# A change to a kernel

A Trainium2 kernel in raw Bass. Each change is traced through the code before it is run; then its result is given, and at the end why.

## The inputs

From the reference program:

~~~python
D_MODEL = 1024
BATCH = 1
SEQ = 512
DEPTH = 1
HEAD_DIM = 64
NSA_HEADS = 8
NSA_KV = 2
NSA_REP = NSA_HEADS // NSA_KV
RWKV_HEADS = 8
NSA_WIDTH = NSA_HEADS * HEAD_DIM
RWKV_WIDTH = RWKV_HEADS * HEAD_DIM
MIX_WIDTH = NSA_WIDTH + RWKV_WIDTH
KV_WIDTH = NSA_KV * HEAD_DIM
ROPE_DIM = HEAD_DIM // 4
ROPE_THETA = 500000.0
CMP_BLOCK = 32
CMP_STRIDE = 16
CMP_HIDDEN = 256
SEL_BLOCK = 64
SEL_TOPK = 8
WINDOW = 512
Q_BLOCK = 128
DECAY_RANK = 64
ICLR_RANK = 64
RWKV_SHIFT_WIDTH = 3 * RWKV_WIDTH + DECAY_RANK + ICLR_RANK
IN_SIZES = (NSA_WIDTH, KV_WIDTH, KV_WIDTH, KV_WIDTH, KV_WIDTH, KV_WIDTH, KV_WIDTH,
            3 * NSA_HEADS, NSA_WIDTH, RWKV_SHIFT_WIDTH, RWKV_WIDTH)
IN_WIDTH = sum(IN_SIZES)
SCALE = HEAD_DIM ** -0.5
RMS_EPS = 1e-6
GN_EPS = 64e-5
NEG_INF = -1e30
FORCE_BONUS = 1e3
DEPTH_2 = 2
CHUNK = 64
N_MIXERS = 2
MEM_LEN = 256
MEM_WIDTH = D_MODEL // 4
MEM_HEADS = 4
MEM_HEAD_DIM = MEM_WIDTH // MEM_HEADS
TOKEN_WIDTH = D_MODEL - MEM_WIDTH
GLA_HEADS = 4
def setup_inputs(seed=0):
    out = dict(first_inputs(seed))
    for name, value in second_inputs(seed + 1).items():
        if name != "x":
            out[name + "_2"] = value
    return out
def setup_inputs(seed=0):
    import zlib
    import numpy as np
    out = dict(_drawn_inputs(seed))
    spreads = {}
    factors = {'cmp_pos_k': 8.0,
     'decay_up': 8.0,
     'k_k': 3.784,
     'gn_b': 2.672,
     'mem_norm_2': 8.0,
     'gla_gate_b_2': 3.416,
     'gla_out_norm_2': 13.524,
     'mem_qk_norm_2': 8.0,
     'conv_b_2': 2.84}
    for name, (base, spread) in spreads.items():
        noise = np.random.default_rng([zlib.crc32(name.encode()), seed]).standard_normal(out[name].shape)
        drawn = base * np.exp(spread * noise) if base else spread * noise
        out[name] = __import__('jax').numpy.asarray(drawn.astype(out[name].dtype))
    for name, factor in factors.items():
        out[name] = (out[name] * factor).astype(out[name].dtype)
    return out
~~~

## The kernel

This version passes the check below. Parts that the changes do not touch are left out, as marked.

~~~python
import math
from contextlib import ExitStack
from dataclasses import dataclass
import numpy as np
import concourse.bass as bass
from concourse import mybir
F32 = mybir.dt.float32
F32R = mybir.dt.float32r
ACT = mybir.ActivationFunctionType
ALU = mybir.AluOpType
AX = mybir.AxisListType
P = 128
T = 512
TT = T // P
# ... lines 15 to 17 left out
HD = 64
# ... lines 19 to 27 left out
CH = 64
NCH = T // CH
# ... lines 30 to 32 left out
TW = 768
DH = 6
GH, GK, GV = 4, 96, 192
# ... lines 36 to 50 left out
    def sb(self, name, shape, dt=F32):
        return self.stack.enter_context(self.nc.sbuf_tensor(f"{self.tag}_{name}", shape, dt))
# ... lines 53 to 58 left out
class Shelf:
    def __init__(self, nc, tag, at):
        self.nc, self.tag, self.at = nc, tag, at
    def sb(self, name, shape, dt=F32):
        self.at = -(-self.at // 32) * 32
        t = self.nc.alloc_sbuf_tensor_at(f"{self.tag}_{name}", shape, dt, offset=self.at)
        self.at += 4 * math.prod(shape[1:])
        assert self.at <= TOP, (self.tag, name, self.at)
        return t
    def over(self, tag, at):
        return Shelf(self.nc, tag, at)
# ... lines 70 to 73 left out
def ticks(program, n):
    for _ in range(n):
        next(program, None)
# ... lines 77 to 80 left out
def weave(plan, dense, side):
    for what in plan:
        next(dense if what else side, None)
    for rest in (dense, side):
        for _ in rest:
            pass
def laid(plan, dense, side):
    for what in plan:
        next(dense if what else side, None)
# ... lines 90 to 92 left out
class Ring:
# ... lines 94 to 104 left out
    def load(self, sp, upto):
        for n in range(self.loaded, min(upto + 1, len(self.tiles), self.limit)):
            if n >= RAWS:
                sp.wait_ge(self.s_lo, n - RAWS + 1)
            sp.dma_start(self.raw[:, n % RAWS, :], self.tiles[n]).then_inc(self.s_in[n % RAWS], 16)
            self.loaded = n + 1
    def round(self, dve, upto):
        for n in range(self.rounded, min(upto + 1, len(self.tiles), self.limit)):
            dve.wait_ge(self.s_in[n % RAWS], 16 * (n // RAWS) + 16)
            if n >= SLOTS:
                dve.wait_ge(self.s_mm, n - SLOTS + 1)
            self.nc.vector.tensor_copy(self.hi[:, n % SLOTS, :], self.raw[:, n % RAWS, :]).then_inc(self.s_hi, 1)
            self.rounded = n + 1
    def rest(self, pool, upto):
        for n in range(self.rested, min(upto + 1, len(self.tiles), self.limit)):
            pool.wait_ge(self.s_hi, n + 1)
            self.nc.gpsimd.tensor_tensor(self.lo[:, n % SLOTS, :], self.raw[:, n % RAWS, :],
                                         self.hi[:, n % SLOTS, :].bitcast(F32), ALU.subtract).then_inc(self.s_lo, 1)
            self.rested = n + 1
# ... lines 124 to 136 left out
class Gained:
    signals = ("sq", "nhi", "nlo", "sum", "ss", "ln", "rstd", "ct", "col")
# ... lines 139 to 153 left out
    def scalar(self, act):
# ... lines 155 to 157 left out
        for j in range(KD):
# ... lines 159 to 162 left out
            nc.scalar.activation(self.hi[:, j, :], self.x[:, j, :], ACT.Copy, scale=self.gain[:, j:j + 1]
# ... lines 164 to 174 left out
        if self.col is not None:
            act.wait_ge(self.s_ct, self.cols + 1)
            nc.scalar.activation(self.col[:, :], self.col_bank, ACT.Copy).then_inc(self.s_col, 1)
# ... lines 178 to 220 left out
class Rows:
    def __init__(self, nc, s_stop, i, ring, n0, tiles, banks, src, order, ready, x, outs, s_x, done=0):
        self.done = done
        self.nc, self.ring, self.n0, self.tiles, self.banks = nc, ring, n0, tiles, banks
        self.src, self.order, self.ready, self.x, self.outs, self.s_x = src, order, ready, x, outs, s_x
# ... lines 226 to 248 left out
    def vector(self, dve, before):
        work = before()
        for i in range(self.done, self.tiles):
            for q in range(4):
                if q == 0:
                    self.ring.round(dve, self.n0 + i + 3)
                else:
                    next(work, None)
                yield
    def scalar(self, act, before):
        work = before()
        for q in range(4 * (self.tiles - self.done)):
            if q % 4:
                next(work, None)
            yield
    def gpsimd(self, pool):
        for i in range(self.done, self.tiles):
            self.ring.rest(pool, self.n0 + i + 3)
            for q in range(4):
                yield
    def sync(self, sp):
        for i in range(self.done, self.tiles):
            self.ring.load(sp, self.n0 + i + 6)
# ... lines 272 to 288 left out
        self.nc, self.ring, self.n0, self.banks, self.src, self.ready, self.free = nc, ring, n0, banks, src, ready, free
# ... lines 290 to 302 left out
class PassedRows:
    def __init__(self, nc, s_stop, i, ring, n0, banks, src, order, ready, x, s_x, free):
        self.nc, self.ring, self.n0, self.banks, self.src, self.order = nc, ring, n0, banks, src, order
        self.ready, self.x, self.s_x, self.s_stop, self.stop0, self.free = ready, x, s_x, s_stop, 3 * i, free
    def one(self, pe, half, pos, kk, b):
        mm = product(self.nc, self.banks[half][b][:, :], self.ring.outputs(self.n0 + pos, kk % 2, b), self.src(self.order[kk]),
                     kk == 0, kk == KD - 1)
# ... lines 310 to 313 left out
    def whole(self, pe, half, pos, i, first=None):
        pe.wait_ge(self.ring.s_lo, self.n0 + pos + 1)
        for kk in (2 * i, 2 * i + 1):
            self.ready(pe, self.order[kk])
            for b in range(4):
                if kk == 0 and first:
                    first(pe, b)
                self.one(pe, half, pos, kk, b)
                if b % 2:
                    yield
    def tensor(self, pe, first):
# ... lines 325 to 328 left out
        for i in range(3):
            pe.wait_ge(self.ring.s_lo, self.n0 + 3 + i + 1)
            for kk in (2 * i, 2 * i + 1):
                for b in (0, 1):
                    self.one(pe, 1, 3 + i, kk, b)
                yield
        for b in (2, 3):
            pe.wait_ge(*self.free[b])
            for i in range(3):
                for kk in (2 * i, 2 * i + 1):
                    self.one(pe, 1, 3 + i, kk, b)
# ... lines 340 to 343 left out
        at = {0: 3, 4: 4, 8: 5, 12: 6, 22: 7, 23: 8, 24: 9, 28: 10}
        for q in range(32):
            yield q, at.get(q)
    def vector(self, dve, before):
        work = before()
        for q, p in self.steps():
            if q >= 28:
                self.add(dve, 0, q - 28)
            if p is not None:
                self.ring.round(dve, self.n0 + p)
            elif q < 12:
                next(work, None)
            yield
    def scalar(self, act, before):
        work = before()
        for q in range(32):
            if q % 4:
                next(work, None)
            yield
    def gpsimd(self, pool):
        for q, p in self.steps():
            if p is not None:
                self.ring.rest(pool, self.n0 + p)
            yield
    def sync(self, sp):
        for q, p in self.steps():
            if p is not None:
                self.ring.load(sp, self.n0 + p + 3)
# ... lines 372 to 388 left out
class FeedForward:
    signals = ("tp", "sc", "c0", "c1", "cv", "sg", "m", "mh", "ml")
    def __init__(self, nc, signals, s_stop, i, k, ring, n_up, n_down, norm, banks, x, s_x, taps, shelf):
        self.nc, self.k, self.i, self.ring, self.n_up, self.norm, self.banks, self.x = nc, k, i, ring, n_up, norm, banks, x
# ... lines 393 to 402 left out
    def sync(self, sp):
        for j in range(FT):
            for q in range(8):
# ... lines 406 to 409 left out
                if q % 4 == 0 and j + q != 4:
                    self.ring.load(sp, self.n_up + 2 * j + q // 4 + 6)
                yield
        for i in range(FT):
            self.ring.load(sp, self.n_up + 2 * FT + i + 6)
# ... lines 415 to 417 left out
        nc, ring, norm = self.nc, self.ring, self.norm
# ... lines 419 to 474 left out
    def vector(self, dve, before):
        ring = self.ring
        for j in range(FT + 1):
            work = self.conv(dve, j - 1) if j else before()
            n = self.n_up + 2 * j
            for q in range(8):
                if q % 4 == 0 and j + q != 4:
                    ring.round(dve, n + q // 4 + 3)
                if q or not j:
                    next(work, None)
                yield
        for i in range(2, FT):
            ring.round(dve, self.n_up + 2 * FT + i + 3)
# ... lines 488 to 492 left out
    def scalar(self, act):
# ... lines 494 to 496 left out
        for j in range(FT):
# ... lines 498 to 512 left out
            nc.scalar.activation(self.m_hi[:, j, :], self.m[:, :], ACT.Copy).then_inc(self.s_mh, 1)
# ... lines 514 to 518 left out
    def gpsimd(self, pool):
        ring = self.ring
        for j in range(FT + 1):
            for q in range(8):
                if q % 4 == 0 and j + q != 4:
                    ring.rest(pool, self.n_up + 2 * j + q // 4 + 3)
# ... lines 525 to 529 left out
        for i in range(2, FT):
            ring.rest(pool, self.n_up + 2 * FT + i + 3)
# ... lines 532 to 534 left out
CT_G, CT_Q, CT_KC, CT_VC, CT_KS, CT_KW, CT_GN, CT_TILES = 0, 4, 8, 9, 10, 11, 12, 16
HALVES = [slice(64 * q, 64 * q + 64) for q in range(2)]
class LayerOneMemory:
    def __init__(self, nc, c, spare):
        a, b, top = c.ring_at, c.hi_at, c.sq_at
        self.other = [t[:, :, :].rearrange("p a c -> p (a c)") for t in spare]
        at = lambda tag, where, name, shape: Shelf(nc, f"l1{tag}", where).sb(name, shape)
        self.ct = at("c", top, "ct", [P, CT_TILES, T])
        self.sq, self.eg = at("q", top, "sq", [P, 2, T]), at("e", top, "eg", [P, 4, T])
        self.sw = at("w", top + 2048 * CT_GN, "sw", [P, TT, 512])
        self.vt = at("c", top + 32768, "vt", [P, TT, 256])
# ... lines 546 to 548 left out
        self.kv = at("k", r + 2048 * RT_WA, "kv", [P, 4, NCH, CH])
# ... lines 550 to 557 left out
        f = Shelf(nc, "l1f", x)
# ... lines 559 to 562 left out
        self.plain = at("n", x, "plain", [P, CMP_H])
        self.en, self.vtok = at("f", x + 8192, "en", [P, 4, T]), at("n", x + 8192, "vtok", [P, 4, NCH, CH])
        self.pos = at("p", x + 16384, "pos", [P, 2, CMP_B // 2])
        s = Shelf(nc, "l1c", x + 16384)
        self.amx, self.ars, self.g_end = s.sb("amx", [P, 64]), s.sb("ars", [P, 64]), s.sb("gend", [P, 4, NCH])
        self.mean, self.var = s.sb("mean", [P, 32]), s.sb("var", [P, 32])
        self.abk = at("b", b, "abk", [P, 4, 4, NCH, CH])
        self.w1k = at("n", b + 16384, "w1", [P, 4, 4, CMP_H])
        s = Shelf(nc, "l1a", a)
# ... lines 572 to 578 stand in the diff
        self.gt, self.gates = s.sb("gt", [24, T]), s.sb("gates", [P, TT, 24])
        self.mask_add, self.mask = s.sb("maskadd", [P, TT, 32]), s.sb("mask", [P, TT, 32])
        self.mx, self.rs = s.sb("mx", [P, 32]), s.sb("rs", [P, 32])
        self.kc = s.sb("kc", [P, 2 * CMP_N])
# ... lines 583 to 589 stand in the diff
        self.z, self.y = at("z", a + 36864, "z", [P, 4, NCH, CH]), at("y", a + 36864, "y", [P, 4, NCH, CH])
    def kr(self, rows, i, cs):
        return self.rt[rows, i:i + 5:4, cs]
class Sparse:
    jobs = [CT_KS, CT_KW, CT_Q, CT_Q + 1, CT_Q + 2, CT_Q + 3]
    order = [("inputs", 0, 0), ("inputs", 1, 0), ("hidden", 0, 0), ("rope", 0, 0), ("hidden", 0, 1), ("rope", 1, 0)]
    order += [("hidden", 0, 2), ("gates", 0, 0), ("hidden", 0, 3), ("plain", 0, 0), ("lift", 0, 0), ("keys", 0, 0)]
    order += [("values", 0, 0), ("scores", 0, 0), ("scores", 1, 0), ("rope", 2, 0), ("softmax", 0, 0),
              ("rope", 3, 0), ("turn", 0, 0), ("rope", 4, 0), ("turn", 1, 0), ("rope", 5, 0), ("read", 0, 0), ("read", 1, 0)]
# ... lines 599 to 602 left out
    def __init__(self, nc, k, m, banks, hi, lo, projected, values):
# ... lines 604 to 614 left out
        (self.s_as, self.s_am, self.s_amx, self.s_ae, self.s_at, self.s_apt, self.s_ao, self.s_ar, self.s_ac, self.s_sg,
# ... lines 616 to 618 left out
    def begin(self, sp):
# ... lines 620 to 622 left out
        for kv, t0 in ((0, CT_KC), (1, CT_VC)):
            sp.dma_start(m.other[kv][0:64, :], m.ct[64:128, t0, :]).then_inc(self.i_other[kv], 16)
            sp.dma_start(m.other[kv][64:128, :], m.ct[0:64, t0, :]).then_inc(self.i_other[kv], 16)
# ... lines 626 to 631 left out
        for kv, i in ((0, 0), (1, 0), (0, 1), (1, 1), (0, 2), (1, 2), (0, 3)):
            self.load(sp, kv, i)
# ... lines 634 to 637 left out
    def load(self, sp, kv, i):
        c = slice(4 * i, 4 * i + 4)
        sp.dma_start(self.weights_of(kv, i), self.k["w1v" if kv else "w1k"][:, c, :]).then_inc(self.i_w1[i], 16)
# ... lines 641 to 643 left out
    def sync(self, sp):
        for what, n, i in self.order:
            if what == "hidden" and i == 0:
                sp.wait_ge(self.s_h, 1)
                self.load(sp, 1, 3)
            yield
    def gpsimd(self, pool):
        nc, m = self.nc, self.m
        for what, n, i in self.order:
            if what == "inputs" and n == 0:
                pool.wait_ge(*self.projected)
                nc.gpsimd.memset(m.xp[:, :, 2 * CMP_N:HD, :], 0.0).then_inc(self.s_pad, 1)
# ... lines 656 to 661 left out
            if what == "mix":
                pool.wait_ge(self.s_mhi, n + 1)
                nc.gpsimd.tensor_tensor(self.lo[:, n, :], m.ct[:, CT_GN + n, :], self.hi[:, n, :].bitcast(F32), ALU.subtract
                                        ).then_inc(self.s_mlo, 1)
            yield
    def tensor(self, pe):
        nc, m, k, b = self.nc, self.m, self.k, self.b
        for what, n, i in self.order:
            if what == "rope":
# ... lines 671 to 679 left out
                nc.tensor.matmul(b[2 + n % 2][:, :], lhsT=m.swap[:, :], rhs=m.ct[:, self.jobs[n], :], start=True, stop=True
# ... lines 681 to 703 left out
            if what == "values":
                pe.wait_ge(self.s_hid, 1)
                pe.wait_ge(self.s_gate, 1)
                for j in range(4):
                    for g in range(2):
                        for ht in range(2):
                            mm = nc.tensor.matmul(b[3][32 * j:32 * j + CMP_N, HD * g:HD * g + HD],
                                                  lhsT=m.hid[:, 1, ht, g * CMP_N:g * CMP_N + CMP_N], rhs=m.w2[:, 1, ht, 0:HD],
                                                  start=(ht == 0), stop=(ht == 1))
                mm.then_inc(self.s_kv, 1)
            if what == "scores" and n == 0:
                pe.wait_ge(self.s_kc, 1)
                pe.wait_ge(self.s_hid, 1)
                for h in range(4):
                    for t in range(TT):
                        c = (4 * h + t) * 32
                        for q, rows in enumerate(HALVES):
                            mm = nc.tensor.matmul(b[q][:, c:c + CMP_N], lhsT=m.ct[rows, CT_Q + h, t * P:t * P + P],
# ... lines 722 to 730 left out
            if what == "read" and n == 0:
                pe.wait_ge(self.s_pt, 2)
                pe.wait_ge(self.s_t2, 6)
                for h in range(8):
                    for t in range(TT):
                        rows = slice(32 * t, 32 * t + 32)
                        mm = nc.tensor.matmul(b[t][:, HD * h:HD * h + HD], lhsT=m.pt[rows, h, :], rhs=m.vc[rows, h // 4, :],
# ... lines 738 to 761 left out
    def unit(self, pe, n):
        nc, m, b, N = self.nc, self.m, self.b, 64
        if n < N and n % 2 == 0:
# ... lines 765 to 771 left out
            for q, rows in enumerate(HALVES):
                mm = nc.tensor.matmul(b[q][:, 0:P * (t + 1)], lhsT=m.ct[rows, CT_Q + h, t * P:t * P + P],
                                      rhs=m.ct[rows, CT_KW if kind else CT_KS, 0:P * (t + 1)], start=True, stop=True)
            mm.then_inc(self.s_as, 1)
        u = n - 2
        if 0 <= u < N:
            h, t, kind = self.units[u]
            pe.wait_ge(self.s_ae, u + 1)
            if u >= 1:
                pe.wait_ge(self.s_apt, u)
            for j in range(t + 1):
                mm = nc.tensor.transpose(b[2][:, P * j:P * j + P], m.pr[:, u % 4, P * j:P * j + P], self.k["ident"][:, :])
            mm.then_inc(self.s_at, 1)
        u = n - 3
        if 0 <= u < N:
            h, t, kind = self.units[u]
            pe.wait_ge(self.s_apt, u + 1)
            if u >= 1:
# ... lines 790 to 796 stand in the diff
        nc, m, b, N = self.nc, self.m, self.b, 64
        for what, n, i in self.order:
            if what == "gates":
                act.wait_ge(*self.projected)
                nc.scalar.activation(m.gt[:, :], m.rt[0:24, RT_GL, :], ACT.Sigmoid).then_inc(self.s_gs, 1)
                nc.scalar.activation(m.ct[:, CT_GN:CT_GN + 4, :], m.ct[:, CT_GN:CT_GN + 4, :], ACT.Silu).then_inc(self.s_sg, 1)
            if what == "plain":
                act.wait_ge(self.s_h, 4)
                act.wait_ge(self.s_rot, 2)
                nc.scalar.activation(m.plain[:, :], b[0][:, 0:CMP_H], ACT.Copy).then_inc(self.s_plain, 1)
# ... lines 807 to 809 left out
                                     b[0][:, CMP_H:2 * CMP_H].rearrange("p (a v c) -> p a v c", a=2, v=2)[:, :, :, 0:2 * CMP_N],
                                     ACT.Silu).then_inc(self.s_hid, 1)
            if what == "softmax":
                act.wait_ge(self.s_d, 4)
                nc.scalar.activation(m.sc[:, :, 0:CMP_N], m.sc[:, :, 0:CMP_N], ACT.Exp).then_inc(self.s_e, 1)
            if what == "unit":
                u = n - 2
                if 0 <= u < N:
                    w = P * (self.units[u][1] + 1)
# ... lines 819 to 825 stand in the diff
                    if n >= 4:
                        act.wait_ge(self.s_at, n - 3)
                    nc.scalar.activation(m.pr[:, n % 4, 0:w], b[n % 2][:, 0:w], ACT.Exp, bias=m.amx[:, n:n + 1],
                                         accum_out=m.ars[:, n:n + 1]).then_inc(self.s_ae, 1)
            if what == "turn":
                act.wait_ge(self.s_tr, n + 1)
                nc.scalar.activation(m.pt[:, 4 * n:4 * n + 4, :], self.b[2 + n][:, :].rearrange("p (h q) -> p h q", h=4), ACT.Copy
                                     ).then_inc(self.s_pt, 1)
            if what == "mix":
# ... lines 835 to 837 left out
                nc.scalar.activation(self.hi[:, n, :], m.ct[:, CT_GN + n, :], ACT.Copy).then_inc(self.s_mhi, 1)
            yield
    def vector(self, dve):
        for what, n, i in self.order:
# ... lines 842 to 869 left out
            if what == "read":
                dve.wait_ge(self.s_o, 1)
                for t in range(2 * n, 2 * n + 2):
                    self.nc.vector.tensor_tensor(
                        self.m.o[:, t, :, :], self.b[t][:, :].rearrange("p (h d) -> p h d", d=HD),
                        self.m.rs[:, :].rearrange("p (h t) -> p h t", t=TT)[:, :, t].unsqueeze(2).broadcast_to([P, 8, HD]),
# ... lines 876 to 878 left out
            if what == "mix":
                dve.wait_ge(self.s_mt, n + 1)
                dve.wait_ge(self.s_sg, 1)
                g = self.m.ct[:, CT_GN + n, :]
# ... lines 883 to 892 left out
    def rotate(self, pool, n):
        nc, m, x = self.nc, self.m, self.m.ct[:, self.jobs[n], :]
# ... lines 895 to 905 left out
    def inputs(self, dve, cross):
# ... lines 907 to 910 left out
        for kv in range(2):
            if cross:
                dve.wait_ge(self.i_other[kv], 32)
            for half, rows in enumerate(HALVES):
                g = 1 - half if cross else half
                src = m.other[kv][rows, :] if cross else m.ct[rows, CT_KC + kv, :]
# ... lines 917 to 947 left out
    def weights(self, dve, n):
# ... lines 949 to 960 left out
        if 0 <= u < N:
# ... lines 962 to 972 left out
            nc.vector.scalar_tensor_tensor(out=m.o[:, t, h, :], in0=b[3][:, 0:HD], scalar=m.ars[:, u:u + 1],
                                           in1=m.o[:, t, h, :], op0=ALU.mult, op1=ALU.add).then_inc(self.s_ac, 1)
class Recurrent:
    order = [("low", 0, 0)] + [("decays", i, 0) for i in range(4)] + [("rates", i, 0) for i in range(4)]
# ... lines 977 to 981 left out
    early = len(order)
# ... lines 983 to 988 left out
    for c in range(NCH):
# ... lines 990 to 997 left out
    def __init__(self, nc, k, m, col, banks, hi, lo, sparse, s_in, projected):
# ... lines 999 to 1008 left out
        (self.s_pre, self.s_prec, self.s_as, self.s_rhs, self.s_pu, self.s_u, self.s_ds, self.s_s1, self.s_tmp, self.s_st,
         self.s_y, self.s_yc) = sems(nc, "rs", "pre", "prec", "as", "rhs", "pu", "u", "ds", "s1", "tmp", "st", "y", "yc")
# ... lines 1011 to 1025 left out
    def gpsimd(self, pool):
        m = self.m
        for what, n, i in self.order:
# ... lines 1029 to 1043 left out
            if what == "as" and n < NCH - 1:
# ... lines 1045 to 1047 left out
                self.nc.gpsimd.tensor_tensor(m.s1[:, :, :], m.s[:, n % 2, :, :], m.kv[:, :, n, :], ALU.add
                                             ).then_inc(self.s_s1, 1)
            if what == "out":
                pool.wait_ge(self.s_mhi, n + 1)
                self.nc.gpsimd.tensor_tensor(self.lo[:, 4 + n, :], m.ct[:, CT_G + n, :], self.hi[:, 4 + n, :].bitcast(F32),
                                             ALU.subtract).then_inc(self.s_mlo, 1)
            yield
    def tensor(self, pe):
        nc, m, k, b = self.nc, self.m, self.k, self.b
        wa = m.rt[:, RT_WA, :]
        for what, n, i in self.order:
# ... lines 1059 to 1149 left out
            if what == "out":
                pe.wait_ge(self.s_sc, n + 1)
                for c in range(NCH):
# ... lines 1153 to 1157 left out
    def turn(self, pe, n):
# ... lines 1159 to 1164 left out
        for c in range(NCH):
# ... lines 1166 to 1171 left out
        which, i, c0 = n // 8, n // 2 % 4, 4 * (n % 2)
# ... lines 1173 to 1184 left out
    def level_g(self, pe, n):
# ... lines 1186 to 1196 left out
        for c in range(NCH):
# ... lines 1198 to 1202 left out
    def level_d(self, pe, n):
# ... lines 1204 to 1209 left out
        for c in range(NCH):
# ... lines 1211 to 1215 left out
        for c in range(NCH):
# ... lines 1217 to 1220 left out
    def step(self, pe, n):
# ... lines 1222 to 1228 left out
        for c in range(NCH):
# ... lines 1230 to 1233 left out
    def pre(self, pe, n):
        m, which, i = self.m, n // 4, n % 4
# ... lines 1236 to 1240 left out
        for c in range(NCH):
# ... lines 1242 to 1245 left out
        mm.then_inc(self.s_pre, 1)
    def scalar(self, act):
        nc, m, b, col = self.nc, self.m, self.b, self.col
        for what, n, i in self.order:
# ... lines 1250 to 1274 left out
            if what == "turn":
# ... lines 1276 to 1279 left out
                nc.scalar.activation(out[:, n % 4, :, :], b[n % 2][:, :].rearrange("p (c t) -> p c t", t=CH), ACT.Copy
                                     ).then_inc(self.s_tc, 1)
            if what == "pair" and n >= 8:
# ... lines 1283 to 1285 left out
                nc.scalar.activation(self.keyed(n - 8), b[2 + n % 2][:, :].rearrange("p (c a t) -> p c a t", c=4, a=2), ACT.Copy
                                     ).then_inc(self.s_pa, 1)
            if what == "level" and n < 4 * self.levels:
# ... lines 1289 to 1294 left out
                nc.scalar.activation(out, b[n % 2][:, :].rearrange("p (c t) -> p c t", t=CH), ACT.Copy
                                     ).then_inc(self.s_gc, 1)
            if what == "u":
# ... lines 1298 to 1300 left out
                nc.scalar.activation(m.u[:, n % 2, :, :], b[1][:, 0:4 * CH].rearrange("p (i t) -> p i t", t=CH), ACT.Copy
                                     ).then_inc(self.s_u, 1)
            if what == "gate":
                act.wait_ge(*self.projected)
                nc.scalar.activation(m.ct[:, CT_G:CT_G + 4, :], m.ct[:, CT_G:CT_G + 4, :], ACT.Silu).then_inc(self.s_sg, 1)
            if what == "level" and 12 <= n < 16:
                j = n - 12
                act.wait_ge(self.s_gb, j + 1)
                nc.scalar.activation(m.ct[:, CT_G + j, :], m.ct[:, CT_G + j, :], ACT.Copy, scale=col["gn_w"][:, j:j + 1]
                                     ).then_inc(self.s_gw, 1)
            if what == "y":
                act.wait_ge(self.s_y, n + 1)
                nc.scalar.activation(m.y[:, :, n, :], b[3][:, 0:4 * CH].rearrange("p (i t) -> p i t", t=CH), ACT.Copy
# ... lines 1314 to 1316 left out
            if what == "mean":
                self.square(act, NCH - 2)
                self.square(act, NCH - 1)
            if what == "var":
                act.wait_ge(self.s_var, NCH)
                nc.scalar.activation(m.var[:, :], m.var[:, :], ACT.Ln, scale=1.0 / HD, bias=self.k["eps"][:, 1:2]
# ... lines 1323 to 1325 left out
            if what == "out":
                act.wait_ge(self.s_m, n + 1)
                nc.scalar.activation(self.hi[:, 4 + n, :], m.ct[:, CT_G + n, :], ACT.Copy).then_inc(self.s_mhi, 1)
# ... lines 1329 to 1346 left out
    def vector(self, dve):
        nc, m, b = self.nc, self.m, self.b
        for what, n, i in self.order:
# ... lines 1350 to 1386 left out
            if what == "pre":
                if n == 0:
                    dve.wait_ge(self.sparse.s_co, 4)
                dve.wait_ge(self.s_pre, n + 1)
# ... lines 1391 to 1399 left out
            if what == "ds" and n < NCH - 1:
                dve.wait_ge(self.s_s1, n + 1)
                dve.wait_ge(self.s_ds, n + 1)
                nc.vector.tensor_tensor(m.tmp[:, :, :], b[2][:, 0:4 * CH].rearrange("p (i t) -> p i t", t=CH), m.s1[:, :, :],
# ... lines 1404 to 1408 left out
                nc.vector.tensor_tensor(m.s[:, (n + 1) % 2, :, :], m.tmp[:, :, :],
                                        m.g_end[:, :, n].unsqueeze(2).broadcast_to([P, 4, CH]), ALU.mult).then_inc(self.s_st, 1)
            if what == "level" and 12 <= n < 16:
# ... lines 1412 to 1415 left out
                nc.vector.scalar_tensor_tensor(out=g, in0=g, scalar=self.col["gn_b"][:, j:j + 1], in1=m.ct[:, CT_G + j, :],
# ... lines 1417 to 1457 left out
    def key(self, dve, j):
        nc, m, col = self.nc, self.m, self.col
        r, kk, key = m.rt[:, RT_R + j, :], m.rt[:, RT_KK + j, :], m.rt[:, RT_K + j, :]
        tmp = m.mixd[:, j % 2, :]
# ... lines 1462 to 1467 left out
        nc.vector.tensor_scalar(tmp, m.aa[:, j, :], -1.0, col["k_a"][:, j:j + 1], ALU.add, ALU.mult).then_inc(self.s_key, 1)
        dve.wait_ge(self.s_key, 4 * j + 2)
        nc.vector.scalar_tensor_tensor(out=key, in0=tmp, scalar=1.0, in1=key, op0=ALU.add, op1=ALU.mult).then_inc(self.s_key, 1)
# ... lines 1471 to 1525 left out
class MemoryNorm:
    n = 3
    def __init__(self, nc, tag, k, mem_gain, mem, m_hi, m_lo, sqm, m_rstd, m_col, m_bank, col_bank, k_gain, gain, s_in):
# ... lines 1529 to 1533 left out
        (self.i_mem, self.s_hi, self.s_lo, self.s_msq, self.s_mss, self.s_ln, self.s_r, self.s_ct, self.s_col,
         self.s_g) = sems(nc, tag, "imem", "hi", "lo", "msq", "mss", "ln", "r", "ct", "col", "g")
# ... lines 1536 to 1548 left out
    def scalar(self, act):
# ... lines 1550 to 1565 left out
        nc.scalar.activation(self.m_col[:, :], self.col_bank[:, 0:2], ACT.Copy).then_inc(self.s_col, 1)
# ... lines 1567 to 1642 left out
class JoinedNorm:
# ... lines 1644 to 1657 left out
    def scalar(self, act):
# ... lines 1659 to 1679 left out
        nc.scalar.activation(self.rstd[:, :], self.banks[1][:, :], ACT.Copy).then_inc(self.s_rstd, 1)
        act.wait_ge(self.s_wide, 2)
        nc.scalar.activation(self.r1[:, :], self.banks[0][:, :], ACT.Copy).then_inc(self.s_r1, 1)
        yield
        act.wait_ge(self.s_ct, 1)
        nc.scalar.activation(self.col[:, :], self.col_bank, ACT.Copy).then_inc(self.s_col, 1)
# ... lines 1686 to 1830 left out
class MemoryKeys:
    n = 2
    def __init__(self, nc, tag, k, tiles, gain, s_in, at, s_g, sq, bank, bank_free, sq_free=None, gains=None):
        self.sq_free, self.gains = sq_free, gains
        self.nc, self.k, self.tiles, self.gain, self.s_in, self.at, self.s_g = nc, k, tiles, gain, s_in, at, s_g
        self.sq, self.bank, self.bank_free = sq, bank, bank_free
        self.s_sq, self.s_ss, self.s_ln, self.s_r, self.s_out = sems(nc, tag, "sq", "ss", "ln", "r", "out")
    def scalar(self, act):
# ... lines 1839 to 1845 left out
        nc.scalar.activation(flat, self.bank[:, :], ACT.Ln, scale=1.0 / HD, bias=self.k["eps"][:, 0:1]).then_inc(self.s_ln, 1)
# ... lines 1847 to 1874 left out
class MemoryAttention:
# ... lines 1876 to 1889 left out
    def scalar(self, act):
# ... lines 1891 to 1901 left out
        for s in range(N + 3):
# ... lines 1903 to 1913 left out
            if 0 <= u < N:
# ... lines 1915 to 1917 left out
                nc.scalar.activation(self.pt[:, u % 2, :], self.b_t[:, :], ACT.Copy).then_inc(self.s_pt, 1)
            yield
        for j in range(2):
            act.wait_ge(self.s_tr, self.j0 + j + 1)
            nc.scalar.activation(self.hi[:, j, :], self.b_s[j][:, :], ACT.Copy).then_inc(self.s_hi, 1)
# ... lines 1923 to 2019 left out
class DiffAttention:
    units = [(h, t) for h in range(DH) for t in range(TT)]
    order = [("squares", 0), ("query", 0), ("roots", 0)]
# ... lines 2023 to 2038 left out
        self.vt, self.s_v, self.v_at, self.bias, self.strip, self.lam = vt, s_v, v_at, bias, strip, lam
# ... lines 2040 to 2058 left out
    def lift(self, act, h):
        act.wait_ge(self.s_ss, 2 * h + 1)
        self.nc.scalar.activation(self.rq[:, h % 3, :], self.b_t[:, 0:8], ACT.Copy).then_inc(self.s_lift, 1)
# ... lines 2062 to 2079 left out
    def scalar(self, act, a, b):
        nc, N = self.nc, len(self.units)
        for what, n in self.order[a:b]:
# ... lines 2083 to 2088 left out
            if what == "turn":
                act.wait_ge(self.s_tr, n + 1)
                nc.scalar.activation(self.hi[:, n, :], self.b_t[:, :], ACT.Copy, scale=self.og[:, 0:1]).then_inc(self.s_mhi, 1)
# ... lines 2092 to 2094 left out
    def exponentials(self, act, n):
        nc, N = self.nc, len(self.units)
        u = n - 2
        if 0 <= u < N:
# ... lines 2099 to 2103 left out
            nc.scalar.activation(self.pt[:, u % 2, 0:w], self.b_t[:, 0:w], ACT.Copy).then_inc(self.s_pt, 1)
# ... lines 2105 to 2296 left out
    def __init__(self, nc, signals, ring, banks, nd=0, na=0, held=()):
        self.nc, self.ring, self.banks = nc, ring, banks
# ... lines 2299 to 2325 left out
        nc, ring = self.nc, self.ring
# ... lines 2327 to 2366 left out
    def vector(self, dve, guard, before=()):
# ... lines 2368 to 2378 left out
        sem, at, col = job.by
# ... lines 2380 to 2421 left out
    order = [("load", 0, 0), ("gates", 0, 0), ("silu", 0, 0), ("sums", 0, 0), ("decay", 0, 0), ("scores", 0, 0), ("turn", 0, 0)]
    after = {1: [0, 1, 2], 3: [3, 4, 5]}
# ... lines 2424 to 2436 left out
class GatedLinear:
    order = gated_order()
# ... lines 2439 to 2441 left out
        self.vt, self.s_eva, self.v_at, self.r_at, self.hi, self.lo = vt, s_eva, v_at, r_at, hi, lo
# ... lines 2443 to 2454 left out
        s.at = max(s.at, t_over.at)
        self.sT, self.kdt = s.sb("sT", [P, 2, TT, P]), s.sb("kdt", [P, 2, TT, GK])
        self.ss, self.junk = s.sb("ss", [P, GH, TT]), small.sb("junk", [P, GV])
        self.S, self.o = over.sb("S", [GK, 2, NCH - 1, GV]), over.sb("o", [P, TT, 2, GV])
# ... lines 2459 to 2554 left out
    def read(self, pe, h, f):
# ... lines 2556 to 2561 left out
        for t in (2 * f, 2 * f + 1):
            at = GV * (t % 2)
            mm = nc.tensor.matmul(self.W[:, at:at + GV], lhsT=self.sT[:, h % 2, t, :], rhs=self.vt[:, t, GV * h:GV * h + GV],
# ... lines 2565 to 2582 left out
    def scalar(self, act, a, b):
        nc = self.nc
        for what, h, i in self.order[a:b]:
# ... lines 2586 to 2606 left out
            if what == "turn":
# ... lines 2608 to 2610 left out
                nc.scalar.activation(self.kdt[:, h % 2, :, :], self.X[:, 0:TT * GK].rearrange("p (t c) -> p t c", t=TT),
                                     ACT.Copy).then_inc(self.s_kc, 1)
# ... lines 2613 to 2620 left out
            if what == "mix":
                act.wait_ge(self.s_m, h + 1)
                nc.scalar.activation(self.hi[:, h, :], self.tile(h), ACT.Copy).then_inc(self.s_mhi, 1)
            yield
    def evacuate(self, act, h, f):
# ... lines 2626 to 2629 left out
        nc.scalar.activation(self.o[:, 2 * f:2 * f + 2, h % 2, :], self.W[:, 0:2 * GV].rearrange("p (t d) -> p t d", t=2),
                             ACT.Copy).then_inc(self.s_oc, 1)
# ... lines 2632 to 2688 left out
    def pick(self, dve, h):
# ... lines 2690 to 2702 left out
        nc.vector.tensor_tensor(self.ke[:, h % 2, :].rearrange("p (c t) -> p c t", t=CH),
                                self.qk[0:GK, GH + h, :].rearrange("p (c t) -> p c t", t=CH),
                                ends.unsqueeze(2).broadcast_to([GK, NCH, CH]), ALU.mult).then_inc(self.s_st, 1)
    def step(self, dve, h, i):
        nc = self.nc
        ends = self.eg[:, h % 2, :].rearrange("p (c t) -> p c t", t=CH)
        for c in range(2 * i, min(2 * i + 2, NCH - 1)):
# ... lines 2710 to 2722 left out
class Common:
    def __init__(self, nc, tag, at):
        s = Shelf(nc, tag, at)
        self.ring_at, self.ring = at, Ring(nc, tag, s)
# ... lines 2727 to 2731 left out
        self.at = at + -(-(s.at - at) // 512) * 512
# ... lines 2733 to 2750 left out
def run(nc, ring, base, plan, dense, side, begin=None, end=None):
    with nc.Block() as block:
        @block.sync
        def _(sp):
            if begin:
                begin(sp)
            ring.load(sp, base + 5)
# ... lines 2758 to 2764 left out
        def _(dve):
            ring.round(dve, base + 2)
# ... lines 2767 to 2771 left out
        def _(pool):
            ring.rest(pool, base + 2)
# ... lines 2774 to 2794 left out
    def vector(self, dve, before=()):
# ... lines 2796 to 2833 left out
    def vector(self, dve, before=()):
# ... lines 2835 to 2851 left out
class TwoLayers:
    def __init__(self, one, two):
        self.one, self.two = one, two
    def sync(self, sp):
        yield from self.one.sync(sp)
        yield from self.two.sync(sp)
    def gpsimd(self, pool):
        yield from self.one.gpsimd(pool)
        yield from self.two.gpsimd(pool)
    def tensor(self, pe):
        yield from self.one.tensor(pe)
        yield from self.two.tensor(pe)
    def scalar(self, act):
        yield from self.one.scalar(act)
        yield from self.two.scalar(act)
    def vector(self, dve):
        yield from self.one.vector(dve)
        yield from self.two.vector(dve, self.one.ff.down[1].adds(dve, 2))
        yield from self.two.ff.down[1].adds(dve)
class Upper:
# ... lines 2872 to 2874 left out
        self.ring = self.c.ring
# ... lines 2876 to 2891 left out
    def feed_forward(self, i, norm, banks):
        n_up, n_down = self.ring.add(self.a[f"w_up{i}"]), self.ring.add(self.a[f"w_down{i}"])
        return FeedForward(self.nc, self.ff_signals, self.s_stop, i, self.k, self.ring, n_up, n_down, norm, banks, self.x,
                           self.s_x, self.c.taps, Shelf(self.nc, f"f{i}", self.c.at))
def second_layer(u, kt1, vt1):
    nc, k, a, col, x, banks, c, ring = u.nc, u.k, u.a, u.col, u.x, u.banks, u.c, u.ring
    s = Shelf(nc, "l2", c.at)
    mix_at = s.at
    m_hi, m_lo = s.sb("mhi", [P, KD, T], F32R), s.sb("mlo", [P, KD, T], F32R)
    mem = Shelf(nc, "mem", mix_at)
    again_at = Shelf(nc, "again", c.hi_at)
    again_hi, again_lo = again_at.sb("hi", [P, KD, MEM], F32R), again_at.sb("lo", [P, KD, MEM], F32R)
    halves = [Shelf(nc, "half0", c.sq_at).sb("x", [P, 4, MEM])]
    mem_hi, mem_lo = mem.sb("hi", [P, KD, MEM], F32R), mem.sb("lo", [P, KD, MEM], F32R)
    halves.append(Shelf(nc, "half1", s.at).sb("x", [P, 4, MEM]))
    mq = s.sb("mq", [P, 2, T])
    qk_at = s.at
    qk, vt, strip = s.sb("qk", [P, 3, 2, T]), s.sb("vt", [P, TT, TW]), s.sb("strip", [P, 3, T])
    mem_in = Shelf(nc, "memin", qk_at).sb("x", [P, KD, MEM])
# ... lines 2911 to 2915 left out
    sqm = Shelf(nc, "sqm", pt_at).sb("x", [P, 4, MEM])
    o_at = s.at
    o = s.sb("o", [P, 3, TT, P])
    pr = Shelf(nc, "pr", o_at).sb("x", [P, 3, 2, MEM])
    m_rstd, m_col, k_gain, lam = s.sb("mrstd", [P, MEM]), s.sb("mcol", [P, 2]), s.sb("kgain", [P, 1]), s.sb("lam", [P, 1])
    D4, S = banks[0:4], banks[4:8]
# ... lines 2922 to 2926 left out
    before = JoinedNorm(nc, "jn", u.norms, k, x, col(C_FINAL), col(C_ATT), both, Shelf(nc, "jn", sc_at + 9216), c.hi, c.lo, c.sq[:, 0:2, :], sqb[0:2, 0, :], c.sm,
                        c.rstd, S[0:2], c.col, S[3][:, 292:296], u.s_x, ring.s_mm, u.base + 8)
    bias = Bias(nc, "bias", k, Shelf(nc, "bi", sc_at), strip, lam, S[0:2], S[3][:, 296:298],
# ... lines 2930 to 2943 left out
    for h in range(DH):
# ... lines 2945 to 2950 left out
        if h % 2:
            v = proj.tokens(n, before, 0, TT, vt[:, :, P * (h - 1):P * (h + 1)], tcol)
# ... lines 2953 to 2960 left out
    attention = DiffAttention(nc, "da", k, s, qk, proj.s_evd, qk_done, vt, proj.s_eva, v_done, bias, strip, lam, sqb, sc, pt, o,
# ... lines 2962 to 2965 left out
    memory = MemoryAttention(nc, u.mem_signals, 0, k, Shelf(nc, "om", c.sq_at), s, mq, proj.s_evd, q_at, kt, keys.s_out, 1,
# ... lines 2967 to 2980 left out
    after = u.norm(1, C_FFN, banks[4], u.s_x, lambda j: 8 + j + 1, rows[0].n0)
    ff = u.feed_forward(0, after, banks)
    ff.free = (u.s_x, 8 + 4)
    part = attention.order.index(("roots", 5))
# ... lines 2985 to 2997 left out
def third_layer(u, low, kt1, vt1, at_k1, at_v1):
    nc, k, a, col, x, banks, c, ring = u.nc, u.k, u.a, u.col, u.x, u.banks, u.c, u.ring
    s = Shelf(nc, "l3", c.at)
    la_over = Shelf(nc, "l3la", c.at + 3 * 4 * T)
    m_hi, m_lo = s.sb("mhi", [P, KD, T], F32R), s.sb("mlo", [P, KD, T], F32R)
    qk, vt = s.sb("qk", [P, 2 * GH, T]), s.sb("vt", [P, TT, TW])
    over = Shelf(nc, "l3s", s.at)
    mem = Shelf(nc, "l3m", s.at)
    mq, pr, pt = mem.sb("mq", [P, 2, T]), mem.sb("pr", [P, 3, 2, MEM]), mem.sb("pt", [P, 2, T])
    s.at += 4 * (2 * (NCH - 1) * GV + TT * 2 * GV)
    D4, S = banks[4:8], banks[0:4]
    done = low.ff.down[1].n0 + low.ff.down[1].tiles
    before = u.norm(2, C_ATT + 24, S[0], u.s_x, lambda j: 16 + j + 1, low.ff.down[0].n0, S[3][:, 292:296])
# ... lines 3011 to 3013 left out
    gated = Shelf(nc, "l3r", c.at + 4 * KD * T).sb("x", [P, 6, T])
# ... lines 3015 to 3018 left out
    def values(n, i):
        v_at.append(proj.tokens(n, before, 0, TT, vt[:, :, 256 * i:256 * i + 256], tcol))
# ... lines 3021 to 3024 left out
        at = proj.features(n + 6 + j, before, 0, T, [r(j)], row)
# ... lines 3026 to 3036 left out
        at = proj.features(n + j, before, 0, T, [r(4 + j)], row)
    r_at.append(at)
    t_at = s.at + 4 * (3 * P + 3 * T)
    t_over = Shelf(nc, "l3t", t_at)
    sq = Shelf(nc, "l3q", t_at).sb("sq", [P, 2, T])[:, :, :]
# ... lines 3042 to 3045 left out
    memory = MemoryAttention(nc, u.mem_signals, 1, k, Shelf(nc, "om3", c.sq_at), mem, mq, proj.s_evd, q_at, kt1, keys.s_out, 1,
                             vt1, proj.s_eva, at_v1, sq, (keys.s_out, 1), pr, pt, m_hi[:, 6:8, :], m_lo[:, 6:8, :], S)
    gla = GatedLinear(nc, "gla", k, s, over, t_over, la_over, Shelf(nc, "l3j", c.sq_at), qk, proj.s_evd, qk_at, vt, proj.s_eva, [v_at[0], v_at[1], v_at[2], v_at[2]],
# ... lines 3049 to 3057 left out
    after = u.norm(3, C_FFN + 24, S[0], u.s_x, lambda j: 24 + j + 1, rows[0].n0)
# ... lines 3059 to 3074 left out
    c.ring.limit = 10 ** 6
# ... lines 3076 to 3086 left out
    at = -(-nc.sbuf_base // 512) * 512
    return at
P1_ORDER = [RT_WA, *range(RT_K, RT_K + 4), *range(RT_R, RT_R + 4), *range(RT_V, RT_V + 4), RT_GL]
class Constants:
# ... lines 3091 to 3095 left out
    def first(self, sp, ring):
        sp.dma_start(self.cols[:, :], self.a["cols"]).then_inc(self.i_cols, 16)
        for j in range(KD):
            sp.dma_start(self.x[:, j, :], self.a["x"][:, j, :]).then_inc(self.i_x[j], 16)
            if j == 0:
                ring.load(sp, 0)
# ... lines 3102 to 3118 left out
def first_layer(nc, k, a, col, cols, x, c, m, banks):
    D4, S = banks[0:4], banks[4:8]
    ring = c.ring
# ... lines 3122 to 3134 left out
    features([m.ct[:, j, :] for j in [CT_KC, CT_VC]])
    compressed = proj.nd
    features([m.ct[:, j, :] for j in [CT_KS, CT_KW]])
    features([m.ct[:, j, :] for j in range(CT_Q, CT_Q + 4)], HD ** -0.5)
    values = proj.tokens(n, norm, 0, TT, m.vt[:, :, :], (norm.s_col, 1, m.col))
    n += 2
    over = n
    features([m.ct[:, j, :] for j in [*range(CT_G, CT_G + 4), *range(CT_GN, CT_GN + 4)]])
# ... lines 3143 to 3147 left out
    recurrent = Recurrent(nc, k, m, c1, S, c.hi, c.lo, sparse, proj.s_evd, projected)
    sparse.slot_free, sparse.compressed = (ring.s_mm, over + 6), (proj.s_evd, compressed)
    sparse.scan_done, sparse.mixed = (recurrent.s_pre, 8), (recurrent.s_fin, 4)
    def guard(dve, n):
        if n >= over:
            dve.wait_ge(recurrent.s_fin, 4)
    opening = [0, 0, 1] * 4 + [1] * 4 + [0] + [1] * 2 + [0]
    first = ([0] + [1] * 4) * recurrent.early
# ... lines 3156 to 3161 stand in the diff
    with nc.Block() as block:
        @block.sync
        def _(sp):
            ring.limit = over + 8
            constants.first(sp, ring)
            ring.load(sp, 2)
            constants.later(sp)
            recurrent.begin(sp)
            weave(first, proj.sync(sp), ticks(recurrent.sync(sp), recurrent.early))
            sparse.begin(sp)
# ... lines 3172 to 3179 stand in the diff
        def _(pe):
            constants.tensor(pe)
            one, dense = recurrent.tensor(pe), proj.tensor(pe)
            laid(opening, dense, ticks(norm.tensor(pe), norm.n))
            constants.matrices(pe)
            weave(first, dense, ticks(one, recurrent.early))
            laid(second + stats, one, sparse.tensor(pe))
            weave(finish, one, head.tensor(pe))
        @block.vector
        def _(dve):
            ring.limit = over + 8
            constants.vector(dve)
            ring.round(dve, 0)
            one, dense, before = recurrent.vector(dve), proj.vector(dve, guard), ticks(norm.vector(dve), norm.n)
            laid([0] * KD, dense, before)
            ring.round(dve, 2)
            laid([0, 0] + [1] * 10, dense, before)
            weave(first, dense, ticks(one, recurrent.early))
            for _ in proj.left:
# ... lines 3199 to 3208 stand in the diff
            ring.round(dve, over + 11)
        @block.scalar
        def _(act):
            constants.scalar(act)
            one, dense = recurrent.scalar(act), proj.scalar(act)
            laid(opening, dense, ticks(norm.scalar(act), norm.n))
            weave(first, dense, ticks(one, recurrent.early))
            for _ in proj.left_scalar:
                pass
            weave(second + stats, one, sparse.scalar(act))
        @block.gpsimd
        def _(pool):
            ring.limit = over + 8
            ring.rest(pool, 2)
# ... lines 3223 to 3230 stand in the diff
def build(nc, a, out):
    with ExitStack() as st:
        m = Memory(nc, st, "all")
        k = dict(a)
        for n, shape in (("ident", [P, P]), ("causal", [P, P]), ("heads", [P, P])):
            k[n] = m.sb(n, shape)
        cols = m.sb("cols", [P, N_COLS])
        k["ones"], k["eps"] = m.sb("ones", [P, P]), m.sb("eps", [P, 4])
        x = m.sb("x", [P, KD, T])
# ... lines 3240 to 3253 left out
def shape_constants():
# ... lines 3255 to 3257 left out
    pair = np.kron(np.eye(2, dtype=f), np.ones((HD, HD), f))
# ... lines 3259 to 3276 left out
    half = HD // 8
    inv = (np.float32(500000.0) ** (-np.arange(half, dtype=f) / f(half))).astype(f)
    ang = (pos.astype(f)[None, :] * inv[:, None]).astype(f)
    cos, sin = np.ones((HD, T), f), np.zeros((HD, T), f)
# ... lines 3281 to 3284 left out
    for b in (0, HD):
# ... lines 3286 to 3318 left out
def lay_out(a):
# ... lines 3320 to 3327 left out
    first += [r(O_Q + HD * (i + 4 * g), O_Q + HD * (i + 4 * g) + HD) for i in range(4) for g in range(2)]
# ... lines 3329 to 3331 left out
    for s in "kv":
        x["w1" + s] = a["cmp_w1_" + s][0].reshape(CMP_B // 2, P, CMP_H).transpose(1, 0, 2)
        w2 = a["cmp_w2_" + s][0].reshape(2, P, HD).transpose(1, 0, 2)
# ... lines 3335 to 3340 left out
    two = lambda v: np.concatenate([v, v])[:, None]
    cols += [two(a["diff_qk_norm_2"][0, i]) for i in range(2)]
    cols += [two(a["mem_qk_norm_2"][i, j]) for i in range(2) for j in range(2)]
# ... lines 3344 to 3349 left out
    x["lam"] = a["diff_lambda_2"][0].reshape(1, 4 * HD)
# ... lines 3351 to 3360 left out
    gla = both(0) + [r(2 * kq + 2 * TW + 16, 2 * kq + 2 * TW + 16 + 256)] + value(0) + sum((gate(j) for j in range(4)), [])
# ... lines 3362 to 3387 left out
~~~

## The check

Each version is built for the chip and then run in the instruction-level simulator with its race detector on. The run must end, and the outputs must be finite and agree with the reference within bounds. A version can fail by a data race, a semaphore race, a deadlock, NaN or inf, wrong values, a read of memory that it has not written, or a refusal by the build. The simulator fills memory that was never written with NaN and refuses most reads of bytes that still belong to an earlier tile.

## Change 1, to the kernel above

~~~diff
--- before.py
+++ after.py
@@ -572,7 +572,7 @@
         self.av = at("a", a, "av", [P, 4, NCH, CH])
         self.sc, self.pt = s.sb("sc", [P, 32, 32]), s.sb("pt", [P, 8, P])
         self.w1v = [at("v", where, f"w1v{i}", [P, 4, CMP_H]) for i, where in enumerate((a + 20480, a + 24576, a + 4096))]
-        self.apt = at("n", s.at, "apt", [P, 2, T])
+        self.apt = self.other
         s.at += 4 * 2 * T
         self.mb = at("a", s.at, "mb", [P, 2, NCH, CH])
         self.s, self.s1, self.tmp = s.sb("s", [P, 2, 4, CH]), s.sb("s1", [P, 4, CH]), s.sb("tmp", [P, 4, CH])
@@ -583,7 +583,9 @@
         self.o = at("o", a + 20480, "o", [P, TT, 8, HD])
         s = Shelf(nc, "l1d", a + 28672)
         self.g = at("g", s.at, "g", [P, 2, NCH, CH])
-        self.rhs, self.u = s.sb("rhs", [P, 2, 4, CH]), s.sb("u", [P, 2, 4, CH])
+        s.at += 4096
+        late = Shelf(nc, "l1u", s.at)
+        self.rhs, self.u = late.sb("rhs", [P, 2, 4, CH]), late.sb("u", [P, 2, 4, CH])
         self.w2, self.hid = s.sb("w2", [P, 2, 2, P]), s.sb("hid", [P, 2, 2, 2 * CMP_N])
         self.swap, self.vc = s.sb("swap", [P, P]), s.sb("vc", [P, 2, HD])
         self.xp = at("x", a + 36864, "xp", [P, 2, HD, CMP_B // 2])
@@ -790,7 +792,7 @@
                 pe.wait_ge(self.s_ac, u)
             at = 128 * kind + HD * (h // 4)
             for j in range(t + 1):
-                mm = nc.tensor.matmul(b[3][:, 0:HD], lhsT=m.apt[:, u % 2, P * j:P * j + P], rhs=m.vt[:, j, at:at + HD],
+                mm = nc.tensor.matmul(b[3][:, 0:HD], lhsT=m.apt[u % 2][:, P * j:P * j + P], rhs=m.vt[:, j, at:at + HD],
                                       start=(j == 0), stop=(j == t))
             mm.then_inc(self.s_ao, 1)
     def scalar(self, act):
@@ -819,7 +821,7 @@
                     act.wait_ge(self.s_at, u + 1)
                     if u >= 2:
                         act.wait_ge(self.s_ao, u - 1)
-                    nc.scalar.activation(m.apt[:, u % 2, 0:w], b[2][:, 0:w], ACT.Copy).then_inc(self.s_apt, 1)
+                    nc.scalar.activation(m.apt[u % 2][:, 0:w], b[2][:, 0:w], ACT.Copy).then_inc(self.s_apt, 1)
                 if n < N:
                     w = P * (self.units[n][1] + 1)
                     act.wait_ge(self.s_amx, n // 2 + 1)
@@ -3156,6 +3158,7 @@
     chunks, tail, keys = recurrent.early, recurrent.tail, sparse.order.index(("keys", 0, 0))
     split = recurrent.order.index(("pair", 8, 0))
     second = spread(split - chunks, keys) + spread(tail - split, sparse.n - keys)
+    early = next(i for i in range(len(second)) if sum(second[:i]) == recurrent.order.index(("u", NCH - 2, 0)) - chunks)
     stats, finish = [1] * (recurrent.last - tail), [0, 1] * 4
     head = Head(nc, ring, over + 8, D4, lambda kk: (c.hi[:, kk, :], c.lo[:, kk, :]),
                 lambda pe, kk: pe.wait_ge(sparse.s_mlo, kk + 1), (sparse.s_m, 4))
@@ -3172,8 +3175,8 @@
             for _ in sparse.sync(sp):
                 pass
             ring.limit = over + 16
+            ring.load(sp, over + 8)
             sp.wait_ge(sparse.s_ac, 64)
-            ring.load(sp, over + 8)
             sp.wait_ge(recurrent.s_rhs, NCH)
             ring.load(sp, over + 8 + 4)
         @block.tensor
@@ -3199,10 +3202,13 @@
                 pass
             dve.wait_ge(constants.i_causal, 16)
             two = sparse.vector(dve)
-            laid(second, one, two)
+            laid(second[:early], one, two)
             ring.limit = over + 16
+            dve.wait_ge(recurrent.s_pre, 8)
+            ring.round(dve, over + 8)
+            laid(second[early:], one, two)
             dve.wait_ge(recurrent.s_y, NCH)
-            ring.round(dve, over + 8)
+            ring.round(dve, over + 9)
             laid([1], one, two)
             ring.round(dve, over + 9)
             weave(stats, one, two)
@@ -3223,8 +3229,10 @@
             one = recurrent.gpsimd(pool)
             weave(first, proj.gpsimd(pool), ticks(one, recurrent.early))
             two = sparse.gpsimd(pool)
-            laid(second, one, two)
+            laid(second[:early], one, two)
             ring.limit = over + 16
+            ring.rest(pool, over + 8)
+            laid(second[early:], one, two)
             ring.rest(pool, over + 9)
             weave(stats, one, two)
     return over + 8
~~~

### Trace

1. Hunks in order.
 - `m.apt`: was [P,2,T] at the `l1a` cursor, becomes `self.other` (two [P,T] views of `spare`). `s.at += 4 * 2 * T` stays.
 - `rhs`, `u`: moved 4096 bytes up, onto a second shelf `late`; `w2`, `hid`, `swap`, `vc` keep their addresses.
 - PE and ACT index `m.apt[u % 2][:, ...]`.
 - `early`: the point in `second` just before recurrent step ("u", 6, 0).
 - SP: `ring.load(sp, over + 8)` goes ahead of `sp.wait_ge(sparse.s_ac, 64)`.
 - DVE: `second` split at `early`; in the gap wait `s_pre` 8 and `ring.round(dve, over + 8)`. After `s_y` 8, `round(over + 9)`.
 - Pool: same split, `ring.rest(pool, over + 8)` in the gap.

2. Numbers. `P1_ORDER` has 1+4+4+4+1 = 14 tiles, then 2, 2, 4, and 2 for `values`: `over` = 24, provided the hidden lines add none. IN_WIDTH 3992 over 128 gives 32 tiles, which agrees. So `over + 8` = 32. A ring tile holds 2 kk x 4 b x 128 floats = 4096 bytes.

3. Ring geometry. The constants and the allocation lines are left out. The calls load 3 ahead of the rounding (`load` n+6, `round` n+3), and `load(over + 12)` with a rest only to `over + 9` fits `s_lo` >= n - 3 + 1, so RAWS = 3. Rounding n+3 at the start of tile n fits SLOTS = 4. 3 + 4 + 4 tiles are 45056 bytes, exactly where `z` at a+36864 plus 8192 ends. Raw first gives raw a..a+12288, and two four-slot buffers from a+12288 and a+28672. Tile 32 takes raw slot 2 (a+8192) and slot 0 of both buffers (a+12288 and a+28672).
 Test of that map against the old waits: raw slot 2 was `apt`, loaded after `s_ac` 64; raw slots 0 and 1 are `av`, loaded after `s_rhs` 8; slot 0 of the pair was rounded after `s_y` 8. All three fit.

4. Is `other` free for `apt`? It is written by `begin` under `i_other`, read by DVE in `inputs` with `cross`. ACT's first `apt` copy waits `s_at` 1, which follows `s_ae`, which needs `s_amx`, issued by DVE in the unit steps, long after `inputs`. Each view has 512 columns, and w reaches 512 at t = 3. Reuse at u = 2 waits `s_ao` 1, u = 63 waits `s_ao` 62. The ping-pong is intact, operands stay in SBUF. What else uses `spare` during layer one is not printed.

5. Is raw slot 2 free for the early load? `sc` is a..a+4096, `pt` a+4096..a+8192, `av` a..a+8192, `w1v[2]` a+4096..a+8192. With `apt` gone nothing printed lies at a+8192..a+12288. The earlier tile 29 is covered by `sp.wait_ge(self.s_lo, 30)`. Moving the load ahead of `s_ac` is closed by that.

6. Do `rhs` and `u` at a+32768..a+36864 strike live bytes? `w2` 32768..34816, `hid` to 35808, `swap` to 36320, `vc` to 36832. Last readers: `swap` in rope 5, `vc` in `read`. PE `read` waits `s_t2` 6, so rope 5 is past; DVE `read` waits `s_o`, and DVE `pre` at n == 0 waits `sparse.s_co` 4. If `s_co` counts the four `read` results (its increment is left out), the later `rhs` writes come after those readers, and `u` follows through `s_pu`. At the far end lo slot 1 is the same place: `rest(over + 9)` needs `s_hi` 34, from a round after `s_y` 8, by which time `rhs` and `u` have been read. Plausibly sound.

7. Is slot 0 of both buffers free at `early`? Buffer at a+28672: `g` and formerly `rhs`, `u`. `g` belongs to the levels before the scan, and `s_pre` 8 is waited for. That half is closed.
 The other is a+12288. Cursor: `sc` 4096 + `pt` 4096 = a+8192, `s.at += 4 * 2 * T` to a+12288. There `mb` is placed without moving the cursor, then `self.s` [P,2,4,64] a+12288..a+14336, `s1` to a+15360, `tmp` to a+16384. The diff leaves these. Hi and lo may be swapped between the two buffers, but both slot 0s are written early, one by DVE and one by Pool.

8. Are `s`, `s1`, `tmp` still live just before ("u", 6)? The scan has NCH = 8 chunks.
 - Pool at "as" n = 6 (`n < NCH - 1`): `tensor_tensor(m.s1, m.s[:, 0], m.kv[:, :, 6, :], ALU.add)`.
 - DVE at "ds" n = 6: waits `s_s1` 7 and `s_ds` 7, reads `m.s1`, writes `m.tmp`, then writes `m.s[:, 1, :, :]` and increments `s_st`.
 - Chunk 7 has still to use that state. "ds" 6 needs the product of u 6, so it comes after the gap.
 So the early tile 32 write covers `s` and `s1` between the production of `s1` for chunk 6 and its use, and "ds" 6 afterwards writes `tmp` and `s` over the rounded weights.

9. Does any wait order it? Before the new round DVE waits `s_pre` 8, which counts the preparatory products, then `s_in[2]` for the raw tile and `s_mm` 29, both about the ring. None of them counts Pool's `s1` for chunk 6; `s_s1` 7 is waited for only at "ds" 6. Pool's read of `s` and write of `s1` can therefore meet DVE's `tensor_copy` into the same bytes. If the buffers are the other way round, it is Pool's rest that writes there, after `s_hi` 33 only, against DVE's "ds" 6 read of `s1` and writes of `tmp` and `s`. The old code had `dve.wait_ge(recurrent.s_y, NCH)` in front of this round; now that wait guards only tile 33 and later.

10. Deadlock? Round 32 needs load 32, which SP issues after `sparse.sync`, whose only wait is `s_h` 1. `s_pre` 8 is met by PE before the chunk steps. Rest 32 needs `s_hi` 33. No cycle is seen. The later `ring.round(dve, over + 9)` repeated is a no-op through `self.rounded`.

11. Weighing: slot 0 at a+12288 holds the scan state until the last chunks, and tile 32 is put there two chunks early with only `s_pre`, `s_in`, `s_mm` ahead. The overlap is present on every schedule, and values would be wrong too, but the unordered access between Pool and DVE is expected to be reported first. The remaining doubt is the hidden Ring allocation, inferred from counts. Forecast: a data race on `s`/`s1`/`tmp`.

Verdict before the run: it fails with a data race (chance of passing: 12 in 100).

### Result

The version failed with a data race.

~~~text
RaceCondition: Single-core race (core 0)
WRITE(b_whi_50) without proper synchronization with prior op READ(l1a_s_96) which is Pool instruction #87, but this WRITE is only synchronized with Pool instructions through #86.
Prior Instruction I-6213 :  PL TensorTensor wait:S[rs_tmp]>=6 out=[dt.float32@l1a_s1_97_set:[[256, 128], [1, 256]]] in=[dt.float32@l1a_s_96_set:[[512, 128], [1, 256]], dt.float32@l1k_kv_66_set+384:[[2048, 128], [512, 4], [1, 64]]] op=AluOpType.add  update:S[rs_s1]++1
Current Instruction I-5275 : DVE TensorCopy wait:S[b_mm]>=29 out=[dt.float32r@b_whi_50_set:[[4096, 128], [1, 1024]]] in=[dt.float32@b_raw_49_set+2048:[[3072, 128], [1, 1024]]]  update:S[b_whi]++1
~~~

## Trying a fix

Steps 7 to 9 found it: DVE's `b_whi_50` copy, waiting `b_mm` 29, is ordered only through Pool #86; Pool #87 is the `s1` add of chunk 6 reading `l1a_s_96`. The scan state must leave slot 0; tiles `CT_KC` and `CT_VC`, dead after `inputs`, hold its 4096 bytes.

~~~diff
--- before.py
+++ after.py
@@ -576,5 +576,8 @@
         s.at += 4 * 2 * T
         self.mb = at("a", s.at, "mb", [P, 2, NCH, CH])
-        self.s, self.s1, self.tmp = s.sb("s", [P, 2, 4, CH]), s.sb("s1", [P, 4, CH]), s.sb("tmp", [P, 4, CH])
+        state = Shelf(nc, "l1state", top + 2048 * CT_KC)
+        self.s, self.s1 = state.sb("s", [P, 2, 4, CH]), state.sb("s1", [P, 4, CH])
+        self.tmp = state.sb("tmp", [P, 4, CH])
+        s.at += 4096
         self.gt, self.gates = s.sb("gt", [24, T]), s.sb("gates", [P, TT, 24])
         self.mask_add, self.mask = s.sb("maskadd", [P, TT, 32]), s.sb("mask", [P, TT, 32])
~~~

`s`, `s1` and `tmp` take 2048 + 1024 + 1024 bytes, exactly the two tiles before `CT_KS`, and the cursor step keeps `gt` and its followers in place. The old slot 0 then holds only `mb`, likely dead once `s_pre` reaches 8. The new risk is a left-out tensor on those two tiles, or a first write of `s` not ordered after `inputs`; both seem unlikely, since the scan follows the levels. A pass is expected. Chance of passing: 77 in 100.

The patched version passed the check.

The pass confirms that `s`, `s1` and `tmp` can live on the `CT_KC` and `CT_VC` tiles; the patched version was not run on a chip. It cures the fault by removing the overlap and gives up no part of the change. That those tiles are "dead after `inputs`", and `mb` "likely dead", rested partly on left-out lines. The `rhs` and `u` move was not tested alone. No other place to mend shows.

## Why change 1 failed

A ring slot may be rounded only after the last use, on each engine, of the tensors that lie in its bytes. Here `dve.wait_ge(recurrent.s_y, NCH)` stood before `ring.round(dve, over + 8)` and protected the scan state; it now guards only the later tiles. A chip would be harmed (not run): the Trainium skill's overview calls engines independent without a semaphore and unsynced access a real hazard.

The trace in hindsight. The forecast was right. Steps 7 to 9 decided it. The inferred numbers hold: tile 32, raw slot 2, three raw slots, four rounded slots, `s_mm` 29. The doubt in step 7, "Hi and lo may be swapped", is settled: the write that meets `s` is to `b_whi`, so hi comes first. Steps 3, 5 and 7 rested on the left-out Ring allocation, and step 6 on the left-out `s_co` increment. The message does not test the `rhs` and `u` move, though the patched version keeps it and passes. The wrong weights and state of step 8 follow from the code, but the run stopped before showing them.

To carry over. When a ring round is moved earlier over reused SBUF, work out the destination slot's bytes, list every tensor still living there, and check that the last read and the last write of each come before the new place: on the rounding engine itself by a wait or an explicit drain, and on every other engine by a wait, directly or through a chain of waits.
